# A change to a kernel

A Trainium2 kernel in raw Bass. Each change is traced through the code before it is run; then its result is given, and at the end why.

## The inputs

From the reference program:

~~~python
D_MODEL = 1024
BATCH = 1
SEQ = 256
DEPTH = 2
N_MIXERS = 2
MLA_HEADS = 8
MLA_Q_RANK = 384
MLA_KV_RANK = 256
MLA_NOPE_DIM = 128
MLA_ROPE_DIM = 64
MLA_V_DIM = 128
ROPE_THETA = 10000.0
MOBA_HEADS = 8
MOBA_HEAD_DIM = D_MODEL // MOBA_HEADS
MOBA_BLOCK = 256
MOBA_TOP_K = 3
REL_BUCKETS = 32
REL_MAX_DISTANCE = 1024
D_FF = 4 * D_MODEL
Q_BLOCK = 128
RMS_EPS = 1e-6
N_MLA_LAYERS = (DEPTH + 1) // 2
N_MOBA_LAYERS = DEPTH // 2
DEPTH_2 = 1
GRID_W = 64
CTX_LEN = 256
EPS = 1e-6
NA_HEADS = 8
HEAD_DIM = 64
NA_WIDTH = NA_HEADS * HEAD_DIM
NA_ROWS = 8
NA_COLS = 16
SSD_HEADS = 8
SSD_HEAD_DIM = 64
SSD_WIDTH = SSD_HEADS * SSD_HEAD_DIM
SSD_GROUPS = 2
SSD_STATE = 128
SSD_CONV = 3
SSD_CHUNK = 128
GN = SSD_GROUPS * SSD_STATE
XBC_WIDTH = SSD_WIDTH + 2 * GN
MIX_WIDTH = NA_WIDTH + SSD_WIDTH
IN_WIDTH = 3 * NA_WIDTH + SSD_WIDTH + XBC_WIDTH + 2 * SSD_HEADS
D_FF_2 = 2816
FFN_CONV = 3
_drawn_inputs = setup_inputs
def setup_inputs(seed=0):
    out = dict(first_inputs(seed))
    for name, value in second_inputs(seed + 1).items():
        if name != "x":
            out[name + "_2"] = value
    return out
def setup_inputs(seed=0):
    import zlib
    import numpy as np
    out = dict(_drawn_inputs(seed))
    spreads = {}
    factors = {'mla_q_a_norm': 5.154,
     'mla_kv_a_norm': 3.461,
     'mla_q_nope_norm': 5.835,
     'mla_q_rope_norm': 8.0,
     'mla_k_nope_norm': 7.248,
     'mla_k_rope_norm': 8.0,
     'moba_q_norm': 8.0,
     'moba_k_norm': 8.0,
     'ctx_2': 5.284,
     'ada_b_2': 4.563,
     'norm1_w_2': 3.671,
     'rpb_2': 8.0,
     'ssd_conv_b_2': 57.518,
     'a_log_2': 3.469,
     'ssd_d_2': 64.0,
     'ssd_norm_w_2': 5.502,
     'norm2_w_2': 3.37,
     'ffn_conv_b_2': 35.345}
    for name, (base, spread) in spreads.items():
        noise = np.random.default_rng([zlib.crc32(name.encode()), seed]).standard_normal(out[name].shape)
        drawn = base * np.exp(spread * noise) if base else spread * noise
        out[name] = __import__('jax').numpy.asarray(drawn.astype(out[name].dtype))
    for name, factor in factors.items():
        out[name] = (out[name] * factor).astype(out[name].dtype)
    return out
~~~

## The kernel

This version passes the check below. Parts that the changes do not touch are left out, as marked.

~~~python
import math
from contextlib import ExitStack
import numpy as np
import concourse.bass as bass
from concourse import mybir
F32 = mybir.dt.float32
F32R = mybir.dt.float32r
I32 = mybir.dt.int32
ALU = mybir.AluOpType
ACT = mybir.ActivationFunctionType
AX = mybir.AxisListType
P = 128
T = 256
D = 1024
KD = D // P
EPS = 1e-6
H = 8
QR, KVR, NOPE, ROPE, VD = 384, 256, 128, 64, 128
FF = 4096
BUCKETS = 32
NA = 512
NST = 128
FF2 = 2816
KF2 = FF2 // P
NEG = -1e30
SLOT = 2048
MAGIC = 12582912.0
COLS = dict(attn_norm=16, mlp_norm=16, c_norm=5, q_nope=1, k_nope=1, moba_q=1, moba_k=1, norm1=8, norm2=8,
            ada_cols=32, conv_w=24, conv_b=8, fconv_w=3 * KF2, fconv_b=KF2, ssd_norm=4, c=8, c_ctx=8)
ROWS = dict(q_rope=ROPE, k_rope=ROPE, table=BUCKETS * H, dt_bias=16, a_log=16, ssd_d=8)
CONSTS = dict(ident=128, upto=256, since=256, after=128, before=128, ones=128, causal=384, grid=128, inv_freq=32,
              thresholds=32)
def starts(sizes):
    at, out = 0, {}
    for name, n in sizes.items():
        out[name] = at
        at += n
    out[None] = at
    return out
CA, RA, KA = starts(COLS), starts(ROWS), starts(CONSTS)
GEMMS = [("mla_in", 4, 4, 2), ("mla_uq", 4, 8, 1), ("mla_ukv", 2, 8, 1), ("mla_o", 4, 4, 2), ("mlp0", 32, 16, 1),
# ... lines 42 to 44 left out
def alternate(steps):
    seq = [(0, 0), (0, 1), (1, 0)]
    for s in range(1, steps):
        seq += [(0, s + 1)] if s + 1 < steps else []
        seq.append((1, s))
    return seq
SMALL = [("h0", 4), ("cT", 3), ("kpe", 1), ("qn", 4), ("kn", 4), ("qp", 2), ("att0", 24), ("m0", 4), ("d0", 4),
# ... lines 52 to 86 left out
MLPS = {"mlp0": "d0", "mlp1": "d1", "glu": "d2"}
GC, GU, RELEASED, SU = plan()
ROOTS = [(0, 2), (2, 8), (8, 56), (0, 2), (0, 2), (8, 40), (0, 2), (0, 2), (0, 2), (0, 2), (0, 2), (0, 2)]
HI0 = dict(h0=0, cT=4, m0=7, h1=11, m1=15, hc=19, hx=23, yT=27, m2=29)
LO = dict(h0=4, m0=8, h1=28, m1=32, hc=52, hx=56, m2=60)
LO0 = dict(mlp0=8, mlp1=32, glu=60)
HID0 = dict(mlp0=0, mlp1=16, glu=32)
def causal_order():
    seq = [("S", 0), ("S", 1)]
    for h in range(H):
        seq.append(("P", h))
        if h + 2 < H:
            seq.append(("S", h + 2))
        seq.append(("O", h))
    return seq, {x: n for n, x in enumerate(seq)}
# ... lines 102 to 116 left out
def spread(ap, at, n):
    dims = [list(x) for x in ap.ap]
    dims.insert(1 + at, [0, n])
    return bass.AP(ap.tensor, ap.offset, dims)
def program(nc, weights, x_in, ctx_in, cols_in, rows_in, consts_in, select_in, pos_col_in, pos_row_in, rpb_in, gates_dram,
            final_dram, out):
    with ExitStack() as stack:
        def sbuf(name, shape, dt=F32):
            return stack.enter_context(nc.sbuf_tensor(name, shape, dt))
        def sem(name):
            return stack.enter_context(nc.semaphore(name))
# ... lines 128 to 134 left out
        arena = sbuf("arena", [P, 14336])
# ... lines 136 to 138 left out
        stat = sbuf("stat", [P, 384])
        half = sbuf("half", [P, 48])
        posc = sbuf("posc", [P, 2], I32)
        posr = sbuf("posr", [P, T], I32)
# ... lines 143 to 146 left out
        ps = [stack.enter_context(nc.psum_tensor(f"bank{i}", [P, 512], F32)) for i in range(8)]
        def col(name, a=0, n=None):
            n = COLS[name] - a if n is None else n
            return cols[:, CA[name] + a:CA[name] + a + n]
        def row(name, a=0, n=None):
            n = ROWS[name] - a if n is None else n
            return rows[:, RA[name] + a:RA[name] + a + n]
        def const(name, a=0, n=None):
            n = CONSTS[name] - a if n is None else n
            return consts[:, KA[name] + a:KA[name] + a + n]
        def view(buf, at, *shape):
            n = int(np.prod(shape))
            flat = buf[:, at:at + n]
            if len(shape) == 1:
                return flat
            names = "abcd"[:len(shape)]
            return flat.rearrange(f"p ({' '.join(names)}) -> p {' '.join(names)}", **dict(zip(names, shape)))
# ... lines 164 to 188 left out
        BT = view(arena, 8192, 2, 2 * T)
        CT = view(arena, 9216, 2, T)
        xsr = view(arena, 9728, 2, NA)
        cxsr = view(arena, 10752, 2, NA)
        Bcr = view(arena, 11776, 2, 2, P)
        cbm = view(arena, 12288, 2, 768)
        cum = arena[0:16, 13824:14336]
        tmp = lambda k: arena[:, 12288 + 64 * k:12352 + 64 * k]
        E = view(arena, 6144, 2, 768)
        Wm = view(arena, 2048, 2, 768)
        select = arena[0:16, 0:2048]
        xsT = view(work, 4096, 4, 2 * T)
        xw = view(work, 2048, 2, 2, NA)
        yrow = view(work, 4096, 2, NA)
        h0T = view(work, 5120, 2, NA)
        gact = view(arena, 1024, 2, T)
        prod_t = view(arena, 2048, 2, T)
        final = arena[:, 8192:8192 + D]
        def above(b):
            return bias[:, 3456:3840] if b % 2 else arena[:, 12032:12416]
        def t5_term(b, h):
            at = 8192 + 384 * (5 * (b % 2) + h - 3)
            return arena[:, at:at + 384]
        def act_pair(which, k, a, n):
            return tuple(acts[:, which, p, k * T + a:k * T + a + n] for p in range(2))
        x_in_sb = sem("x_loaded")
        ctx_in_sb = sem("ctx_loaded")
        params_in = sem("params_loaded")
        select_in_sb = sem("select_loaded")
        rpb_loaded = sem("rpb_loaded")
        w_loaded = [sem(f"w_loaded{i}") for i in range(2)]
        hi_ready, lo_ready = sem("w_hi_ready"), sem("w_lo_ready")
        gemm_ready, down_used = sem("gemm_ready"), sem("chunk_used")
        out_hi, hidden_hi, glu_taps = sem("head_out_hi_ready"), sem("hidden_hi_ready"), sem("glu_outer_taps")
        act_hi, act_lo = sem("activation_hi_ready"), sem("activation_lo_ready")
        final_in, gates_in = sem("final_loaded"), sem("gates_loaded")
        t5_start, t5_above, t5_terms = sem("t5_started"), sem("t5_above"), sem("t5_terms")
        gemm_free = [sem(f"gemm_free{i}") for i in range(4)]
        small_ready = sem("small_ready")
        small_free = [sem(f"small_free{i}") for i in range(4)]
        dve_step, act_step, pool_step = sem("dve_step"), sem("act_step"), sem("pool_step")
        normed = sem("rows_normed")
        latents_normed, heads_normed = sem("latents_normed"), sem("heads_normed")
        sq_ready, sq_used = sem("squares_ready"), sem("squares_used")
        angles, rotations = sem("angles_ready"), sem("rotations_ready")
        max_ready, exp_done, probs_ready = sem("max_ready"), sem("exp_done"), sem("probs_ready")
        silu_c = sem("silu_c")
        ada_in = [sem(f"ada_in{i}") for i in range(2)]
        ada_used = sem("ada_used")
        means_ready, roots_ready, half_set = sem("means_ready"), sem("roots_ready"), sem("half_set")
        conv_mid, conv_act = sem("conv_centre"), sem("conv_activated")
        sp_abs, sp_exp, sp_u, sp_ln = (sem("softplus_" + n) for n in ("abs", "exp", "one_plus", "ln"))
        a_exp, dA_ready, ecum_ready = sem("a_exp"), sem("dA_ready"), sem("exp_cum")
        later_exp, xw_ready, seg_exp = sem("later_exp"), sem("xw_ready"), sem("seg_exp")
        w_mat, y_used, nqk_ready = sem("mask_matrix_ready"), sem("mask_matrix_used"), sem("nqk_rotated")
        glu_mid, glu_act = sem("glu_centre"), sem("glu_activated")
        out_ready, stored = sem("out_ready"), sem("stored")
        def gbank(u):
            return ps[u % 4]
        def sbank(u):
            return ps[4 + u % 4]
        def gemm_out(eng, u, i=None):
            eng.wait_ge(gemm_ready, u + 1 if i is None else 4 * i + (u + 1))
        def gemm_gone(eng, u):
            eng.wait_ge(gemm_free[u % 4], u // 4 + 1)
        def small_out(eng, u):
            eng.wait_ge(small_ready, u + 1)
        def small_gone(eng, u):
            eng.wait_ge(small_free[u % 4], u // 4 + 1)
        class Steps:
            def __init__(self, eng, semaphore):
                self.eng, self.sem, self.n, self.turn = eng, semaphore, 0, 0
            def step(self, ins):
                ins.then_inc(self.sem, 1)
                self.n += 1
            def settle(self):
                self.eng.wait_ge(self.sem, self.n + self.turn)
            def enter(self, i, per, first=0):
                self.turn, self.per, self.before = per * i - per * first if first else per * i, per, self.n
            def leave(self, turns):
                assert self.n == self.before + self.per
                self.turn, self.n = 0, self.before + self.per * turns
        seq_c, unit_c = causal_order()
        seq_w, unit_w = window_order()
        def released(eng, c, i=None, per=0):
            kind, value = RELEASED[c]
            semaphore = {"gemm": gemm_ready, "down": down_used, "small": small_ready}[kind]
            eng.wait_ge(semaphore, value if i is None else per * i + value)
        def chunk_width(c):
            for name, n, _, _ in GEMMS:
                j = c - GC[name]
                if 0 <= j < n:
                    key = name if name != "glu" else "glu_down" if alternate(22)[j][0] else "glu_up"
                    return weights[key].shape[2]
        CHUNKS = GC["glu"] + 44
        def quarters_of(n):
            return att[:, 2048 + 512 * n:2560 + 512 * n].rearrange("p (a b) -> p a b", a=4)
        def tokens_of(which, part_, k, t):
            return acts[:, which, part_, :].rearrange("p (k n) -> p k n", n=T)[:, k:k + 4, t * P:(t + 1) * P]
        block = stack.enter_context(nc.Block())
        @block.sync
        def _(sp):
            sp.dma_start(x[:, :, :], x_in).then_inc(x_in_sb, 16)
            def load(name, j, i=None, pitch=0):
                c = GC[name] + j
                is_down, at = alternate(22)[j] if name == "glu" else (0, j)
                w = weights[{0: "glu_up", 1: "glu_down"}[is_down] if name == "glu" else name]
                if c >= 2:
                    sp.wait_ge(lo_ready, c - 1 if i is None else pitch * i + (c - 1))
                src = w[at] if i is None else w[pitch * i + at]
                sp.dma_start(raw[:, c % 2, 0:w.shape[2]], src).then_inc(w_loaded[c % 2], 16)
            def load_all(name):
                for j in range(weights[name].shape[0]):
                    load(name, j)
            def load_loop(name, a, pitch, turns):
                with sp.Fori(0, turns) as i:
                    for j in range(pitch):
                        load(name, a + j, i, pitch)
            def load_mlp(name, turns):
                for j in range(3):
                    load(name, j)
                load_loop(name, 3, 8, turns)
                for j in range(3 + 8 * turns, weights[name].shape[0]):
                    load(name, j)
            for name in ("mla_in", "mla_uq", "mla_ukv", "mla_o"):
                load_all(name)
            load_mlp("mlp0", 3)
            load_loop("qkv", 0, 4, 3)
            load_all("moba_o")
            sp.wait_ge(gemm_ready, GU["mlp1"])
            sp.dma_start(ctx, ctx_in).then_inc(ctx_in_sb, 16)
            load_mlp("mlp1", 3)
            sp.wait_ge(ada_used, 24)
            sp.dma_start(bias[:, :], rpb_in).then_inc(rpb_loaded, 16)
            for name in ("dt", "xs", "bc", "q", "k", "z", "v"):
                load_all(name)
            load("out", 0)
            load("out", 1)
            small_out(sp, SU["nk"] + 1)
            sp.dma_start(select, select_in).then_inc(select_in_sb, 16)
            load("out", 2)
            load("out", 3)
            for j in range(2):
                load("glu", j)
            sp.wait_ge(gemm_ready, GU["out"])
            sp.dma_start(final, final_dram).then_inc(final_in, 16)
            load("glu", 2)
            with sp.Fori(0, 5) as i:
                for j in range(8):
                    c = GC["glu"] + 3 + j
                    w = weights["glu_up" if (j % 2 == 0) else "glu_down"]
                    sp.wait_ge(lo_ready, 8 * i + (c - 1))
                    sp.dma_start(raw[:, c % 2, 0:w.shape[2]], w[4 * i + (2 + j // 2 if j % 2 == 0 else 1 + j // 2)])\
                        .then_inc(w_loaded[c % 2], 16)
            load("glu", 43)
            for t in range(2):
                sp.wait_ge(out_ready, t + 1)
                sp.dma_start(out[:, t, :], xn[:, t, :]).then_inc(stored, 16)
            sp.wait_ge(stored, 32)
        @block.gpsimd
        def _(pool):
            pool.memset(half[:, :], -0.5).then_inc(half_set, 1)
            pool.wait_ge(half_set, 1)
            def roots(first, last):
                for n in range(first, last):
                    a, b = ROOTS[n]
                    pool.wait_ge(means_ready, n + 1)
                    pool.tensor_tensor(stat[:, a:b], stat[:, a:b], half[:, 0:b - a], ALU.pow).then_inc(roots_ready, 1)
            roots(0, 4)
            pool.wait_ge(t5_start, 1)
            def add_terms(b, i=None):
                pool.wait_ge(t5_terms, b if i is None else 2 * i + b)
                for h in range(3, H):
                    acc = bias[:, 384 * h:384 * (h + 1)]
                    pool.tensor_tensor(acc, acc, t5_term(b, h), ALU.add).then_inc(pool_step, 1)
            with pool.Fori(0, (BUCKETS - 2) // 2) as i:
                add_terms(1, i)
                pool.wait_ge(pool_step, 10 * i + 5)
                add_terms(2, i)
                pool.wait_ge(pool_step, 10 * i + 10)
            add_terms(BUCKETS - 1)
            pool.wait_ge(pool_step, 5 * (BUCKETS - 1))
            roots(4, 6)
            pool.wait_ge(small_ready, SU["att1"] + 24)
            for j in range(2):
                pool.dma_start(bias[:, 2048 * j:2048 * j + 2048], weights["ada"][j]).then_inc(ada_in[j], 16)
            roots(6, 8)
            with pool.Fori(1, 12) as i:
                for u in range(2):
                    pool.wait_ge(ada_used, 2 * i + (u - 1))
                    pool.dma_start(bias[:, 2048 * u:2048 * u + 2048], weights["ada"][2 * i + u])\
                        .then_inc(ada_in[u], 16)
            roots(8, len(ROOTS))
        @block.tensor
        def _(pe):
            def small_start(u):
                if u >= 4:
                    pe.wait_ge(small_free[u % 4], u // 4)
            def gemm_start(u, i=None):
                if u >= 4:
                    pe.wait_ge(gemm_free[u % 4], u // 4 if i is None else i + u // 4)
            def weights_in(c, i=None, pitch=0):
                pe.wait_ge(lo_ready, c + 1 if i is None else pitch * i + (c + 1))
            def slot(c, kts, width):
                return tuple(split[:, c % 2, p, 0:kts * width].rearrange("p (k n) -> p k n", k=kts) for p in range(2))
            def product(out_, a, b, first, last):
                pe.matmul(out_, a[0], b[0], start=first, stop=False)
                pe.matmul(out_, a[0], b[1], start=False, stop=False)
                return pe.matmul(out_, a[1], b[0], start=False, stop=last)
            def flip(u, pieces):
                small_start(u)
                for at, src in pieces:
                    k, m = src.shape[0], src.shape[1]
                    ins = pe.transpose(sbank(u)[0:m, at:at + k], src, ident[0:k, 0:k])
                ins.then_inc(small_ready, 1)
            def rows_to_cols(name, count):
                for t in range(2):
                    pe.wait_ge(normed, count + t + 1)
                    for half in range(2):
                        flip(SU[name] + 2 * t + half,
                             [(P * f, xn[:, t, (4 * half + f) * P:(4 * half + f + 1) * P]) for f in range(4)])
            def rows_units(c, u, kts, width, piece, lhs, group=1, i=None, pitch=0):
                pieces = range(0, width, piece)
                for g in range(group):
                    weights_in(c + g, i, pitch)
                    w = slot(c + g, kts, width)
                    for m, a in enumerate(pieces):
                        for t in range(len(lhs)):
                            n = u + len(lhs) * m + t
                            if g == 0:
                                gemm_start(n, i)
# ... lines 420 to 427 left out
            def rows_gemm(name, chunks, kts, width, piece, lhs, group=1):
                per = len(lhs) * (width // piece)
                for j in range(0, chunks, group):
                    rows_units(GC[name] + j, GU[name] + per * (j // group), kts, width, piece, lhs, group)
            def rows_of(which, kts=0):
                return [lambda k, t=t: act_pair(which, kts + k, t * P, P) for t in range(2)]
            def cols_unit(c, u, feats, which, i=None, pitch=0, start_=True):
                w = slot(c, KD, 256)
                gemm_start(u, i)
                for n, (f, wh) in enumerate(zip(feats, which)):
                    for k in range(KD):
                        ins = product(gbank(u)[:, n * T:(n + 1) * T], tuple(p[:, k, f * P:(f + 1) * P] for p in w),
                                      act_pair(wh, k, 0, T), k == 0, k == KD - 1)
                ins.then_inc(gemm_ready, 1)
# ... lines 442 to 444 left out
                def up(n, s, i=None):
                    weights_in(c0 + n, i, 8)
                    cols_unit(c0 + n, u0 + s, (0, 1), (0, 0), i)
# ... lines 448 to 473 left out
            def causal_attention(name, scores, value, count):
                for kind, h in seq_c:
                    u = SU[name] + unit_c[(kind, h)]
                    if kind == "S":
                        small_start(u)
                        scores(u, h)
                    elif kind == "P":
                        pe.wait_ge(probs_ready, count + h + 1)
                        pr = att[:, 1024 + 512 * (h % 2):1024 + 512 * (h % 2) + 384]
                        flip(u, [(0, pr[:, 256:384]), (P, pr[:, 0:128]), (2 * P, pr[:, 128:256])])
                    else:
                        small_gone(pe, SU[name] + unit_c[("P", h)])
                        small_start(u)
                        pt = att[:, 2048 + 1024 * (h % 2):2048 + 1024 * (h % 2) + 384]
                        pe.matmul(sbank(u)[:, 0:T], value(0, h), pt[:, 0:T], start=True, stop=False)
                        pe.matmul(sbank(u)[:, P:T], value(1, h), pt[:, T:384], start=False, stop=True)\
                            .then_inc(small_ready, 1)
# ... lines 491 to 516 left out
            def scores0(u, h):
                a = 64 * (h % 2)
                b = sbank(u)
                pe.matmul(b[:, 0:T], qnT[:, h, P:T], knT[:, h, :], start=True, stop=False)
                pe.matmul(b[:, 0:T], qpT[a:a + 64, h // 2, P:T], kpT[a:a + 64, :], start=False, stop=True)
                pe.matmul(b[:, T:384], qnT[:, h, 0:P], knT[:, h, 0:P], start=True, stop=False)
                pe.matmul(b[:, T:384], qpT[a:a + 64, h // 2, 0:P], kpT[a:a + 64, 0:P], start=False, stop=True)\
                    .then_inc(small_ready, 1)
# ... lines 525 to 542 left out
            def scores1(u, h):
                b = sbank(u)
                pe.matmul(b[:, 0:T], q1T[:, h, P:T], k1T[:, h, :], start=True, stop=True)
                pe.matmul(b[:, T:384], q1T[:, h, 0:P], k1T[:, h, 0:P], start=True, stop=True)\
                    .then_inc(small_ready, 1)
# ... lines 548 to 571 left out
            for t in range(2):
                for half in range(2):
                    flip(SU["hc"] + 2 * t + half,
                         [(P * f, ctx[:, t, (4 * half + f) * P:(4 * half + f + 1) * P]) for f in range(4)])
            rows_to_cols("hx", 10)
            pe.wait_ge(act_lo, LO["hx"])
# ... lines 578 to 693 left out
            def segment(h):
                u = SU["seg"] + h
                small_start(u)
                for d in range(2):
                    ins = pe.matmul(sbank(u)[:, d * T:(d + 1) * T], select[:, (8 * d + h) * P:(8 * d + h + 1) * P],
                                    cum[:, d * T:(d + 1) * T], start=True, stop=True)
                ins.then_inc(small_ready, 1)
# ... lines 701 to 741 left out
        def _(act):
# ... lines 743 to 746 left out
            def copy(out_, in_, scale=None):
                if scale is None:
                    return act.activation(out_, in_, ACT.Copy)
                return act.activation(out_, in_, ACT.Copy, scale=scale)
            def split_hi(c, i=None, pitch=0):
                loads = 16 * (c // 2 + 1)
                act.wait_ge(w_loaded[c % 2], loads if i is None else 8 * pitch * i + loads)
                n = chunk_width(c)
                copy(split[:, c % 2, 0, 0:n], raw[:, c % 2, 0:n]).then_inc(hi_ready, 1)
            def used(c, i=None, pitch=0):
                per = {"gemm": 4, "down": pitch // 2}.get(RELEASED[c][0], 0)
                released(act, c, i, per)
                if c + 2 < CHUNKS:
                    split_hi(c + 2, i, pitch)
            def empty(u, dst, n=512, scale=None, a=0):
                gemm_out(act, u)
                src = gbank(u)[:, a:a + n]
                copy(dst, src, scale).then_inc(gemm_free[u % 4], 1)
            def small_empty(u, dst, n=512, scale=None):
                small_out(act, u)
                copy(dst, sbank(u)[:, 0:n], scale).then_inc(small_free[u % 4], 1)
            def pair(buf, n):
                return buf[:, 2 * n:2 * n + 2, 0:T]
            def halves(u, n=2, m=T):
                return sbank(u)[:, 0:n * m].rearrange("p (a b) -> p a b", a=n)
            def pair_empty(u, dst, scale=None):
                small_out(act, u)
                copy(dst, halves(u), scale).then_inc(small_free[u % 4], 1)
            def cols_hi(name, which=0):
                for n in range(4):
                    small_gone(act, SU[name] + n)
                    copy(tokens_of(which, 0, 4 * (n % 2), n // 2), quarters_of(n)).then_inc(act_hi, 1)
            def mlp(name, steps, turns, hidden, beside=None):
                c0, seq = GC[name], alternate(steps)
                def chunk(n, i=None):
                    used(c0 + n, i, 8)
                    if not seq[n][0]:
                        hidden(seq[n][1], i)
                    if beside:
                        beside(n, i)
# ... lines 787 to 815 left out
                for m in range(8):
                    u, t, p = GU[name] + m, m % 2, m // 2
                    if m % per == 0:
                        used(GC[name] + m // per)
                    gemm_out(act, u)
                    if n >= 2:
                        act.wait_ge(sq_used, n - 1)
                    w = 192 if each == 192 else NOPE
                    src = gbank(u)[:, 0:2 * each].rearrange("p (a b) -> p a b", a=2)[:, :, 0:w]
                    sq = att[:, 512 * (n % 2):512 * (n % 2) + 2 * w].rearrange("p (a b) -> p a b", a=2)
                    act.activation(sq, src, ACT.Square).then_inc(sq_ready, 1)
                    copy(dst[:, t, 2 * each * p:2 * each * (p + 1)], gbank(u)[:, 0:2 * each])\
                        .then_inc(gemm_free[u % 4], 1)
                    n += 1
            small_empty(SU["kpe"], kpT, T)
            for n in range(4):
                pair_empty(SU["qn"] + n, pair(qnT, n), col("q_nope"))
            for n in range(4):
                pair_empty(SU["kn"] + n, pair(knT, n), col("k_nope"))
            for n in range(2):
                pair_empty(SU["qp"] + n, pair(qpT, n))
            def causal_attention(name, count):
                def probabilities(h):
                    b = h % 2
                    act.wait_ge(max_ready, count + h + 1)
                    for tile, a, n in ((1, 0, 256), (0, 256, 128)):
                        ins = act.activation(att[:, 1024 + 512 * b + a:1024 + 512 * b + a + n],
                                             att[:, 512 * b + a:512 * b + a + n], ACT.Exp,
                                             bias=stat[:, 56 + 2 * b + tile:57 + 2 * b + tile],
                                             accum_out=stat[:, 60 + 2 * b + tile:61 + 2 * b + tile])
                    ins.then_inc(exp_done, 1)
                def transposed(h):
                    u = SU[name] + unit_c[("P", h)]
                    small_empty(u, att[:, 2048 + 1024 * (h % 2):2048 + 1024 * (h % 2) + 384], 384)
                def head_out(h):
                    u = SU[name] + unit_c[("O", h)]
                    small_out(act, u)
                    copy(acts[:, 1, 0, h * T:(h + 1) * T], sbank(u)[:, 0:T]).then_inc(out_hi, 1)
                for h in range(H + 2):
                    if h < H:
                        probabilities(h)
                    if 1 <= h <= H:
                        transposed(h - 1)
                    if h >= 2:
                        head_out(h - 2)
            causal_attention("att0", 0)
            def all_used(name, n):
                for j in range(n):
                    used(GC[name] + j)
            def t5_terms_of(b, i=None):
                if b == 0:
                    return
                k = 0 if i is None else i
                act.wait_ge(t5_above, 8 * k + b)
                if b > 2:
                    act.wait_ge(pool_step, 40 * k + 5 * (b - 2))
                for h in range(3, H):
                    ins = copy(t5_term(b, h), above(b), deltas[:, bass.ds(8 * H * k + (H * b + h), 1)])
                ins.then_inc(t5_terms, 1)
            def square_relu(name, beside=None):
                def hidden(s, i=None):
                    u = GU[name] + s
                    act.activation(relu_t[:, s % 2, :], gbank(u)[:, :], ACT.Relu).then_inc(gemm_free[u % 4], 1)
                    act.wait_ge(gemm_free[u % 4], u // 4 + 1 if i is None else i + (u // 4 + 1))
                    act.activation(acts[:, 1, 0, 512 * (s % 2):512 * (s % 2) + 512], relu_t[:, s % 2, :], ACT.Square)\
                        .then_inc(hidden_hi, 1)
                mlp(name, 16, 3, hidden, beside)
            all_used("mla_o", 4)
            cols_hi("m0")
            square_relu("mlp0", t5_terms_of)
            cols_hi("h1")
            c0, u0 = GC["qkv"], GU["qkv"]
            with act.Fori(0, 2) as i:
                for j in range(4):
                    used(c0 + j, i, 4)
                    for m in range(j - 1, j + 1) if j % 2 else ():
                        u = u0 + m
                        gemm_out(act, u, i)
                        act.wait_ge(sq_used, 4 * i + (15 + m))
                        act.activation(att[:, 512 * (m % 2):512 * (m % 2) + 512], gbank(u)[:, :], ACT.Square)\
                            .then_inc(sq_ready, 1)
                        copy(qkv[:, m % 2, bass.ds(i * 1024 + 512 * (m // 2), 512)], gbank(u)[:, :])\
                            .then_inc(gemm_free[u % 4], 1)
            for j in range(4):
                used(c0 + 8 + j)
                for m in range(j - 1, j + 1) if j % 2 else ():
                    empty(u0 + 8 + m, qkv[:, m % 2, 2048 + 512 * (m // 2):2560 + 512 * (m // 2)])
            for n in range(4):
                pair_empty(SU["q1"] + n, pair(q1T, n), col("moba_q"))
            for n in range(4):
                pair_empty(SU["k1"] + n, pair(k1T, n), col("moba_k"))
            causal_attention("att1", H)
            all_used("moba_o", 4)
            cols_hi("m1")
            square_relu("mlp1")
            cols_hi("hc", 1)
            cols_hi("hx")
            used(GC["dt"])
            act.wait_ge(sp_abs, 1)
            act.activation(tmp(2), tmp(1), ACT.Exp, scale=-1.0).then_inc(sp_exp, 1)
            act.activation(stat[:, 80:96], row("a_log"), ACT.Exp).then_inc(a_exp, 1)
            act.wait_ge(sp_u, 1)
            act.activation(tmp(4), tmp(3), ACT.Ln).then_inc(sp_ln, 1)
            conv_units = [(GU["xs"] + f, xsT[:, f, :], 512) for f in range(4)] \
                + [(GU["bc"] + g, BT[:, g, :], 512) for g in range(2)] \
                + [(GU["bc"] + 2 + g, CT[:, g, :], 256) for g in range(2)]
            for j in range(4):
                used(GC["xs"] + j)
                for n in (2 * j, 2 * j + 1):
                    u, y, m = conv_units[n]
                    gemm_out(act, u)
                    act.activation(y, gbank(u)[:, 0:m], ACT.Identity, scale=col("conv_w", 3 * n + 1, 1),
                                   bias=col("conv_b", n, 1)).then_inc(conv_mid, 1)
                for n in (2 * j, 2 * j + 1):
                    u, y, m = conv_units[n]
                    gemm_gone(act, u)
                    act.activation(y, y, ACT.Silu).then_inc(conv_act, 1)
            all_used("q", 2)
            for j in range(2):
                used(GC["k"] + j)
# ... lines 936 to 961 left out
            def pair_out(p):
                gemm_out(act, GU["na_o"] + p)
                copy(acts[:, 1, 0, p * T:(p + 1) * T], gbank(GU["na_o"] + p)[:, 0:T]).then_inc(out_hi, 1)
# ... lines 965 to 993 left out
            def glu(s, i=None):
                u, b, k = GU["glu"] + s, s % 2, 0 if i is None else i
                w = cols[:, bass.ds(12 * k + (CA["fconv_w"] + 3 * s + 1), 1)]
                bb = cols[:, bass.ds(4 * k + (CA["fconv_b"] + s), 1)]
                act.activation(gact[:, b, :], gbank(u)[:, 0:T], ACT.Identity, scale=w, bias=bb).then_inc(glu_mid, 1)
                act.wait_ge(glu_taps, 4 * k + (s + 1))
                act.activation(gact[:, b, :], gact[:, b, :], ACT.Silu).then_inc(glu_act, 1)
                act.wait_ge(gemm_free[u % 4], u // 4 + 1 + k)
                copy(acts[:, 1, 0, 512 * b:512 * b + T], prod_t[:, b, :]).then_inc(hidden_hi, 1)
            mlp("glu", 22, 4, glu)
        @block.vector
        def _(v):
# ... lines 1006 to 1008 left out
            def inverse_rms(at, widths):
                a = at
                for n, width in widths:
                    ins = v.tensor_scalar(stat[:, a:a + n], stat[:, a:a + n], 1.0 / width, EPS, ALU.mult, ALU.add)
                    a += n
                    if (n, width) != widths[-1] or a - at != sum(w[0] for w in widths):
                        step(ins)
                ins.then_inc(means_ready, 1)
                roots.append((at, a))
                assert roots[-1] == ROOTS[len(roots) - 1]
                v.wait_ge(roots_ready, len(roots))
            def sum_squares(src, junk, at):
                step(v.tensor_tensor_reduce(out=junk, in0=src, in1=src, scale=1.0, scalar=0.0, op0=ALU.mult,
                                            op1=ALU.add, accum_out=stat[:, at:at + 1]))
            def norm_rows(src, dst, junk):
                for t in range(2):
                    sum_squares(src[:, t, :], junk[:, t, :], t)
                settle()
                inverse_rms(0, [(2, D)])
                for t in range(2):
                    v.tensor_scalar(dst[:, t, :], src[:, t, :], stat[:, t:t + 1], None, ALU.mult).then_inc(normed, 1)
            def quarters(u):
                return sbank(u)[:, :].rearrange("p (a b) -> p a b", a=4)
            def split_lo(c, i=None, pitch=0):
                v.wait_ge(hi_ready, c + 1 if i is None else pitch * i + (c + 1))
                n = chunk_width(c)
                v.tensor_tensor(split[:, c % 2, 1, 0:n], raw[:, c % 2, 0:n], split[:, c % 2, 0, 0:n].bitcast(F32),
                                ALU.subtract).then_inc(lo_ready, 1)
            def used(c, i=None, pitch=0):
                if c + 2 < CHUNKS:
                    split_lo(c + 2, i, pitch)
            def all_used(name, n):
                for j in range(n):
                    used(GC[name] + j)
# ... lines 1043 to 1063 left out
            def scaled_lo(name, n, k0, tiles, gain, hi):
                u = SU[name] + n
                v.wait_ge(act_hi, hi)
                for a in range(tiles):
                    at = (k0 + a) * T
                    ins = v.scalar_tensor_tensor(acts[:, 1, 1, at:at + T], sbank(u)[:, a * T:(a + 1) * T],
                                                 gain[:, a:a + 1], acts[:, 1, 0, at:at + T].bitcast(F32),
                                                 ALU.mult, ALU.subtract)
                    if a < tiles - 1:
                        step(ins)
                ins.then_inc(small_free[u % 4], 1)
            def add_units(units, ns, small=False, gate=None):
                free, bank = (small_free, sbank) if small else (gemm_free, gbank)
                for n in ns:
                    u, half, t = units + n, n // 2, n % 2
                    dst = x[:, t, 512 * half:512 * (half + 1)]
                    (small_out if small else gemm_out)(v, u)
                    if gate is None:
                        v.tensor_tensor(dst, bank(u)[:, :], dst, ALU.add).then_inc(free[u % 4], 1)
                    else:
                        tm = att[:, 512 * n:512 * (n + 1)]
                        v.tensor_tensor(tm, bank(u)[:, :], gates[:, gate, 512 * half:512 * (half + 1)], ALU.mult)\
                            .then_inc(free[u % 4], 1)
                for n in ns:
                    (small_gone if small else gemm_gone)(v, units + n)
                if gate is not None:
                    for n in ns:
                        half, t = n // 2, n % 2
                        dst = x[:, t, 512 * half:512 * (half + 1)]
                        step(v.tensor_tensor(dst, dst, att[:, 512 * n:512 * (n + 1)], ALU.add))
                    settle()
            def project_to_x(name, gate=None):
                for j in range(4):
                    used(GC[name] + j)
                    if j % 2:
                        add_units(GU[name], (j - 1, j), gate=gate)
            def mlp(name, steps, turns, per, hidden, beside=None, peel=0):
                c0, seq = GC[name], alternate(steps)
                def chunk(n, i=None):
                    used(c0 + n, i, 8)
                    if not seq[n][0]:
                        hidden(seq[n][1], i)
                    if beside:
                        beside(n, i)
# ... lines 1108 to 1221 left out
            def causal_attention(name, scale, bias_of, count):
                def logits(h):
                    b = h % 2
                    u = SU[name] + unit_c[("S", h)]
                    small_out(v, u)
                    lg = att[:, 512 * b:512 * b + 384]
                    v.scalar_tensor_tensor(lg, sbank(u)[:, 0:384], scale, bias_of(h), ALU.mult, ALU.add)\
                        .then_inc(small_free[u % 4], 1)
                    small_gone(v, u)
                    step(v.tensor_reduce(stat[:, 57 + 2 * b:58 + 2 * b], lg[:, 0:256], AX.X, ALU.max, negate=True))
                    v.tensor_reduce(stat[:, 56 + 2 * b:57 + 2 * b], lg[:, 256:384], AX.X, ALU.max, negate=True)\
                        .then_inc(max_ready, 1)
                def normalise(h):
                    b = h % 2
                    v.wait_ge(exp_done, count + h + 1)
                    step(v.reciprocal(stat[:, 64 + 2 * b:66 + 2 * b], stat[:, 60 + 2 * b:62 + 2 * b]))
                    settle()
                    pr = att[:, 1024 + 512 * b:1024 + 512 * b + 384]
                    step(v.tensor_scalar(pr[:, 0:256], pr[:, 0:256], stat[:, 65 + 2 * b:66 + 2 * b], None, ALU.mult))
                    v.tensor_scalar(pr[:, 256:384], pr[:, 256:384], stat[:, 64 + 2 * b:65 + 2 * b], None, ALU.mult)\
                        .then_inc(probs_ready, 1)
                def head_lo(h):
                    u = SU[name] + unit_c[("O", h)]
                    v.wait_ge(out_hi, count + h + 1)
                    v.tensor_tensor(acts[:, 1, 1, h * T:(h + 1) * T], sbank(u)[:, 0:T],
                                    acts[:, 1, 0, h * T:(h + 1) * T].bitcast(F32), ALU.subtract)\
                        .then_inc(small_free[u % 4], 1)
                for h in range(H + 2):
                    if h < H:
                        logits(h)
                    if 1 <= h <= H:
                        normalise(h - 1)
                    if h >= 2:
                        head_lo(h - 2)
# ... lines 1256 to 1259 left out
            def square_relu(name):
                def hidden(s, i=None):
                    u, b = GU[name] + s, s % 2
                    v.wait_ge(gemm_free[u % 4], u // 4 + 1 if i is None else i + (u // 4 + 1))
                    step(v.tensor_tensor(square_t[:, b, :], relu_t[:, b, :], relu_t[:, b, :], ALU.mult))
                    settle()
                    v.wait_ge(hidden_hi, HID0[name] + s + 1 if i is None else 4 * i + (HID0[name] + s + 1))
                    v.tensor_tensor(acts[:, 1, 1, 512 * b:512 * b + 512], square_t[:, b, :],
                                    acts[:, 1, 0, 512 * b:512 * b + 512].bitcast(F32), ALU.subtract)\
                        .then_inc(act_lo, 1)
                return hidden
            table = row("table")
            step(v.tensor_scalar(dist[:, 0:256], posr[:, :], -1.0, posf[:, 1:2], ALU.mult, ALU.add))
            step(v.tensor_scalar(dist[:, 256:384], posr[:, 0:P], -1.0, posf[:, 0:1], ALU.mult, ALU.add))
            step(v.tensor_tensor(deltas[:, H:], table[:, H:], table[:, 0:-H], ALU.subtract))
            for h in range(H):
                ins = v.tensor_scalar(bias[:, 384 * h:384 * h + 384], const("causal"), table[:, h:h + 1], None, ALU.add)
                if h < H - 1:
                    step(ins)
            ins.then_inc(t5_start, 1)
            v.wait_ge(t5_start, 1)
            def bucket_step(b, i=None):
                if b == 0:
                    return
                k = 0 if i is None else i
                settle()
                if b > 2:
                    v.wait_ge(t5_terms, 8 * k + (b - 2))
                v.tensor_scalar(above(b), dist, const("thresholds")[:, bass.ds(8 * k + b, 1)], None, ALU.is_ge)\
                    .then_inc(t5_above, 1)
                v.wait_ge(t5_above, 8 * k + b)
                for h in range(3):
                    acc = bias[:, 384 * h:384 * h + 384]
                    step(v.scalar_tensor_tensor(acc, above(b), deltas[:, bass.ds(8 * H * k + (H * b + h), 1)], acc,
                                                ALU.mult, ALU.add))
            mlp("mlp0", 16, 3, 28, square_relu("mlp0"), bucket_step)
            add_units(SU["d0"], range(4), small=True)
            norm_rows(x, xn, xn)
            cols_out("h1", col("attn_norm", 8, 8))
            with v.Fori(0, 2) as i:
                for j in range(4):
                    used(GC["qkv"] + j, i, 4)
                    for m in range(j - 1, j + 1) if j % 2 else ():
                        v.wait_ge(sq_ready, 4 * i + (17 + m))
                        sq = att[:, 512 * (m % 2):512 * (m % 2) + 512].rearrange("p (a b) -> p a b", a=4)
                        v.tensor_reduce(stat[:, bass.ds(8 * i + (8 + 16 * (m % 2) + 4 * (m // 2)), 4)], sq, AX.X,
                                        ALU.add).then_inc(sq_used, 1)
            for j in range(8, 12):
                used(GC["qkv"] + j)
            v.wait_ge(sq_used, 24)
            inverse_rms(8, [(32, P)])
            for u in range(12):
                gemm_gone(v, GU["qkv"] + u)
            for t in range(2):
                qk = qkv[:, t, 0:2 * D].rearrange("p (h d) -> p h d", d=P)
                ins = v.tensor_tensor(qk, qk, spread(stat[:, 8 + 16 * t:24 + 16 * t], 1, P), ALU.mult)
                if t:
                    ins.then_inc(heads_normed, 1)
                else:
                    step(ins)
            v.wait_ge(pool_step, 5 * (BUCKETS - 1))
            causal_attention("att1", 1.0 / math.sqrt(P), lambda h: bias[:, 384 * h:384 * h + 384], H)
            project_to_x("moba_o")
            norm_rows(x, xn, xn)
            cols_out("m1", col("mlp_norm", 8, 8))
            v.wait_ge(ctx_in_sb, 16)
            norm_rows(ctx, ctx, xn)
            v.wait_ge(silu_c, 1)
            def ada_half(n, i=None):
                if not 3 <= n < 3 + 24:
                    return
                k = 0 if i is None else i
                chunk, half_ = (n - 3) // 2, (n - 3) % 2
                v.wait_ge(ada_in[half_], 64 * k + 16 * (chunk + 1))
                if half_:
                    v.wait_ge(ada_used, 8 * k + (2 * chunk + 1))
                outs = [(0, chunk * 512)] + ([(1, (12 + chunk) * 512)] if i is None else [])
                for kk in range(4):
                    w = bias[:, 2048 * half_ + 512 * kk:2048 * half_ + 512 * (kk + 1)]
                    if kk:
                        settle()
                    for who, at in outs:
                        dst = arena[:, bass.ds(2048 * k + (4096 + at), 512)]
                        if half_ == 0 and kk == 0:
                            ins = v.tensor_scalar(dst, w, sc[:, who, 0:1], None, ALU.mult)
                        else:
                            ins = v.scalar_tensor_tensor(dst, w, sc[:, who, 4 * half_ + kk:4 * half_ + kk + 1], dst,
                                                         ALU.mult, ALU.add)
                        if kk == 3 and (who, at) == outs[-1]:
                            ins.then_inc(ada_used, 1)
                        else:
                            step(ins)
            mlp("mlp1", 16, 3, 28, square_relu("mlp1"), ada_half, peel=1)
            add_units(SU["d1"], range(4), small=True)
            norm_rows(x, xn, xn)
            u = SU["ada"]
            small_out(v, u)
            step(v.tensor_tensor(adac[:, 0:32], sbank(u)[:, 0:32], col("ada_cols"), ALU.add))
            v.tensor_tensor(adac[:, 32:48], sbank(u)[:, 32:48], col("ada_cols", 0, 16), ALU.add)\
                .then_inc(small_free[u % 4], 1)
            settle()
            small_gone(v, u)
            for dst, scale, gain in ((48, 8, "norm1"), (56, 24, "norm2"), (64, 40, "norm1")):
                step(v.scalar_tensor_tensor(adac[:, dst:dst + 8], adac[:, scale:scale + 8], 1.0, col(gain),
                                            ALU.add, ALU.mult))
            v.wait_ge(gates_in, 16)
            for g in range(4):
                u = SU["ada"] + 1 + g
                small_out(v, u)
                v.tensor_tensor(gates[:, g // 2, 512 * (g % 2):512 * (g % 2) + 512], sbank(u)[:, :],
# ... lines 1370 to 1478 left out
            def window_logits(i):
                h, t, b = i // 2, i % 2, i % 2
                u = SU["na"] + unit_w[("S", i)]
                small_out(v, u)
                bs = bias[:, (8 * t + h) * T:(8 * t + h + 1) * T]
                step(v.tensor_tensor(sbank(u)[:, 0:T], sbank(u)[:, 0:T], bs, ALU.add))
                settle()
                v.tensor_reduce(stat[:, 56 + b:57 + b], sbank(u)[:, :], AX.X, ALU.max, negate=True)\
                    .then_inc(max_ready, 1)
            def window_normalise(i):
                b = i % 2
                small_gone(v, SU["na"] + unit_w[("S", i)])
                step(v.reciprocal(stat[:, 64 + b:65 + b], stat[:, 60 + b:61 + b]))
                settle()
                pr = att[:, 1024 + 512 * b:1536 + 512 * b]
                v.tensor_scalar(pr, pr, stat[:, 64 + b:65 + b], None, ALU.mult).then_inc(probs_ready, 1)
            def pair_lo(p):
                u = GU["na_o"] + p
                v.wait_ge(out_hi, 2 * H + p + 1)
                v.tensor_tensor(acts[:, 1, 1, p * T:(p + 1) * T], gbank(u)[:, 0:T],
                                acts[:, 1, 0, p * T:(p + 1) * T].bitcast(F32), ALU.subtract)\
                    .then_inc(gemm_free[u % 4], 1)
# ... lines 1501 to 1509 left out
            def decay(h):
                u = SU["seg"] + h
                small_out(v, u)
                for n, (a, e, src, t) in enumerate(parts):
                    c = 256 + 16 * t + h if n < 2 else 256 + 32 + 16 * t + 8 + h
                    ins = v.tensor_scalar(E[:, h % 2, a:e], sbank(u)[:, src:src + e - a], stat[:, c:c + 1], 0.0,
                                          ALU.subtract, ALU.min)
                    if n == 3:
                        ins.then_inc(small_free[u % 4], 1)
                    else:
                        step(ins)
            def matrix(h):
                v.wait_ge(seg_exp, h + 1)
                if h >= 2:
                    v.wait_ge(y_used, h - 1)
                for n, (a, e, src, t) in enumerate(parts):
                    c = 96 + 16 * t + h if n < 2 else 96 + 16 * t + 8 + h
                    ins = v.scalar_tensor_tensor(Wm[:, h % 2, a:e], E[:, h % 2, a:e], stat[:, c:c + 1],
                                                 cbm[:, h // 4, a:e], ALU.mult, ALU.mult)
                    if n == 3:
                        ins.then_inc(w_mat, 1)
                    else:
                        step(ins)
# ... lines 1533 to 1610 left out
def t5_thresholds():
    n = np.arange(1, 4096)
    exact = BUCKETS // 2
    large = exact + (np.log(n.astype(np.float32) / np.float32(exact)) / np.float32(math.log(1024 / exact))
                     * np.float32(BUCKETS - exact)).astype(np.int32)
    bucket = np.where(n < exact, n, np.minimum(large, BUCKETS - 1))
    return np.array([0] + [n[bucket >= b][0] for b in range(1, BUCKETS)], np.float32)
def constants():
    i = np.arange(P)
# ... lines 1620 to 1622 left out
    def put(name, a):
        c[:, KA[name]:KA[name] + CONSTS[name]] = a
# ... lines 1625 to 1642 left out
def kernel(**inputs):
# ... lines 1644 to 1646 left out
    def chunks(w, kts, width):
        k, n = w.shape
        w = w.reshape(k // (P * kts), kts, P, n // width, width)
        return np.ascontiguousarray(w.transpose(3, 0, 2, 1, 4).reshape(-1, P, kts * width))
# ... lines 1651 to 1654 left out
    def mlp(layer):
        parts = (chunks(g["mlp_w_in"][layer], KD, 256), chunks(g["mlp_w_out"][layer], 2, D))
        return np.stack([parts[down][step] for down, step in alternate(FF // 256)])
# ... lines 1658 to 1668 left out
    def tiles(a):
        return a.reshape(-1, P).T
# ... lines 1671 to 1712 left out
    def dram(name, a):
        arrays[name] = a
        return nc.dram_tensor(name, a.shape, mybir.dt.from_np(a.dtype), kind="ExternalInput").ap()
# ... lines 1716 to 1719 left out
    out = nc.dram_tensor("out", (P, 2, D), F32, kind="ExternalOutput").ap()
# ... lines 1721 to 1725 left out
~~~

## The check

Each version is built for the chip and then run in the instruction-level simulator with its race detector on. The run must end, and the outputs must be finite and agree with the reference within bounds. A version can fail by a data race, a semaphore race, a deadlock, NaN or inf, wrong values, a read of memory that it has not written, or a refusal by the build. The simulator fills memory that was never written with NaN and refuses most reads of bytes that still belong to an earlier tile.

## Change 1, to the kernel above

~~~diff
--- before.py
+++ after.py
@@ -862,8 +862,9 @@
             def all_used(name, n):
                 for j in range(n):
                     used(GC[name] + j)
-            def t5_terms_of(b, i=None):
-                if b == 0:
+            def t5_terms_of(n, i=None):
+                b = n - 1
+                if b < 1:
                     return
                 k = 0 if i is None else i
                 act.wait_ge(t5_above, 8 * k + b)
@@ -883,6 +884,7 @@
             all_used("mla_o", 4)
             cols_hi("m0")
             square_relu("mlp0", t5_terms_of)
+            t5_terms_of(BUCKETS)
             cols_hi("h1")
             c0, u0 = GC["qkv"], GU["qkv"]
             with act.Fori(0, 2) as i:
~~~

### Trace

1. The diff, in its order.
- `t5_terms_of(n, i)` now sets `b = n - 1` and returns if `b < 1`. Touched: the waits on `t5_above` and `pool_step`, the reads of `above(b)` and `deltas`, the writes of `t5_term(b, h)` in `arena`, and the `t5_terms` increment.
- After `square_relu("mlp0", t5_terms_of)` one call `t5_terms_of(BUCKETS)` is added, giving b = 31 with i = None.

2. Which n reach the function? `beside(n, i)` is called per chunk, and mlp0 has 32 chunks. The body that drives the Scalar engine's loop is left out. The printed lines give its shape: the loader runs 0..2, then `load_loop(name, 3, 8, turns)` with three turns, then 27..31. `mlp(name, 16, 3, ...)` uses the same three turns, and `used(c0 + n, i, 8)` uses the same pitch. So n = 3..10 carries i = 0..2, and n = 0..2 and 27..31 carry None.

3. Are all buckets still produced once? Plain n = 1, 2 give b = 0 (returns) and 1. The loop gives b = 2..9 with k = 0, 1, 2: buckets 2..9, 10..17, 18..25. The tail gives 26..30, and the added call gives 31. That is 31 increments of `t5_terms`, which matches the last `add_terms(BUCKETS - 1)`, waiting for 31. The count closes.

4. Do the operands follow? The `deltas` column is `8 * H * k + (H * b + h)`; for k = 1, b = 2 that is 80 + h, which is bucket 10. `above(b)` and `t5_term` choose by b % 2, and 8k is even, so parity agrees. At b = 31 the column is 248 + h, at most 255, inside BUCKETS * H = 256. Closed.

5. Can the lag deadlock? The Vector engine at bucket b waits `t5_terms` for `8 * k + (b - 2)`. The Scalar engine produces bucket b - 2 at chunk b - 1, and needs only `t5_above` = b - 2, raised two Vector chunks earlier. Pool's adds need only `t5_terms`. No cycle shows in these lines. The reuse of `above` is guarded too: the Vector engine overwrites bucket b - 2's mask only after that `t5_terms` count.

6. Is reuse of the term slots still guarded? The guard is `if b > 2: act.wait_ge(pool_step, 40 * k + 5 * (b - 2))`. There are two slots by parity, so writing bucket B needs Pool's five adds of bucket B - 2.
- Trip k = 0: n = 3, b = 2, no wait; bucket 2 is the slot's first use, so none is needed. n = 4, b = 3 waits for 5; n = 10, b = 9 waits for 35.
- Trip k = 1: n = 3, b = 2. The Python test `b > 2` is false when the body is emitted, so no wait exists in any trip. This write is bucket 10 and needs `pool_step` >= 40. The last wait passed was 35, at bucket 9.
- Trip k = 2: the same for bucket 18, which needs 80 while the last wait passed was 75.
With the earlier numbering the loop's b began at 3, so the test was true for every loop entry.

7. Does anything else order bucket 10's write after Pool's reads of bucket 8? The write `copy(t5_term(b, h), above(b), ...)` for h = 3 covers arena 8192..8575. Pool reads the same bytes for bucket 8 in `pool.tensor_tensor(acc, acc, t5_term(b, h), ALU.add)`. Those reads start at `t5_terms` = 8 and finish at `pool_step` = 40. The Scalar engine's other wait, `t5_above` >= 10, comes from the Vector engine. That engine waits `t5_terms` >= 8 (the Scalar engine's own increment) and no `pool_step` until before `causal_attention("att1", ...)`. The printed waits in `used` and `hidden` concern weights, matmuls, and Vector or Scalar work, and Pool's next `roots` come after all the adds. `pool_step` >= 35 covers bucket 7 only. The Trainium skill's architecture page says engines run in parallel and synchronize only through semaphores, so elapsed time over a chunk is no order. Nothing printed closes the pair.

8. Is the tail guarded? n = 27, b = 26 waits for 120, and the added b = 31 waits `t5_above` >= 31 and `pool_step` >= 145, covering bucket 29. The added copies precede `cols_hi("h1")` in the Scalar stream. No fault found there.

9. Weighing: counts, operands and progress hold. The one fault is the write-after-read on arena 8192..10111: the first copies of loop trips 1 and 2 against Pool's adds of buckets 8 and 16. The order is missing on every schedule. Wrong bias values would follow only if Pool really lagged, so the race detector should report first.

Verdict before the run: it fails with a data race (chance of passing: 4 in 100).

### Result

The version failed with a data race.

~~~text
RaceCondition: Single-core race (core 0)
WRITE(arena) without proper synchronization with prior op READ(arena) which is Pool instruction #46, but this WRITE is only synchronized with Pool instructions through #45.
Prior Instruction I-520 :  PL TensorTensor wait:S[t5_terms]>=R[Pool_tmp_517] out=[dt.float32@bias_set+1152:[[4096, 128], [1, 384]]] in=[dt.float32@bias_set+1152:[[4096, 128], [1, 384]], dt.float32@arena_set+8192:[[14336, 128], [1, 384]]] op=AluOpType.add  update:S[pool_step]++1
Current Instruction I-5084 : ACT Activation out=[dt.float32@arena_set+8192:[[14336, 128], [1, 384]]] in=[dt.float32@arena_set+12032:[[14336, 128], [1, 384]], 0, dt.float32@bias_set:R[Activation_tmp_5082][[4096, 128], [1, 1]], 0] func=ActivationFunctionType.Copy 
~~~

## Trying a fix

Steps 6 and 7 found it: I-5084 writes `arena` at 8192, which Pool #46 (I-520) reads; the synchronization reaches only #45. The repair must emit the `pool_step` wait at b = 2 too, where `40 * k + 5 * (b - 2)` gives 0, 40 and 80.

~~~diff
--- before.py
+++ after.py
@@ -869,5 +869,5 @@
                 k = 0 if i is None else i
                 act.wait_ge(t5_above, 8 * k + b)
-                if b > 2:
+                if b >= 2:
                     act.wait_ge(pool_step, 40 * k + 5 * (b - 2))
                 for h in range(3, H):
~~~

Buckets 10 and 18 now wait for 40 and 80, the adds of buckets 8 and 16; trip 0 waits for 0 and passes at once. Those adds need only `t5_terms` already raised, so no cycle arises. The Vector guard `if b > 2` keeps its numbering, with its loop starting at b = 3. The remaining risk is the late bucket 31 meeting reuse of a buffer in left-out lines, which is unlikely. Chance of passing: 91 in 100.

The patched version passed the check.

The run confirms that the reported race is gone and that the lag by one chunk builds and ends with right values; the patched version was not run on a chip. The patch cures the fault: buckets 10 and 18 now wait for the adds of buckets 8 and 16. It gives up no part of the change, and trip 0's wait for 0 holds nothing back. That the Vector loop starts at b = 3 is inferred, since the lines of its `mlp` that drive the loop are left out. The try's "Those adds need only `t5_terms` already raised" is too short: before the adds of buckets 8 and 16 Pool also waits for `pool_step` 35 and 75, which its own earlier adds raise, so no cycle follows.

## Why change 1 failed

A Python test inside a `Fori` body is decided when the body is emitted, and the decision holds for all trips. Before the change the loop's lowest b was 3, so `if b > 2:` kept the wait on each entry; the change made it 2, and that entry lost the wait in every trip.

On a chip the fault could give wrong bias values: the Trainium skill's architecture page says that engines synchronize only through semaphores, and none orders this pair. No run on a chip is shown.

The trace in hindsight. Steps 6 and 7 decided it, and both hold. Step 5 is too short where it says that the Scalar engine "needs only `t5_above` = b - 2": most buckets also wait for `pool_step`, as step 6 quotes, which closes no cycle. Its "Pool's adds need only `t5_terms`" is too short in the same way: Pool first waits for `t5_start`, and between buckets it waits for `pool_step` from its own adds, which closes no cycle either. Step 2 rested on the left-out loop in `mlp`, inferred from the loader; the register-indexed `deltas` operand in the message supports it. The failing run settles that no left-out wait orders the reported pair. Trip 2's pair is not named by the message; the printed code gives it the same gap, and the patched version closes both with one line.

To carry over. When a change alters the index values that a `Fori` body is emitted with, recheck each Python test that drops a wait for the first use: if one of those values now lies inside the exempt range, later trips lose the wait too, and they race unless something else orders the reuse.
